# A change to a kernel

A Trainium2 kernel in Tile for eight cores. Each change is traced through the code before it is run; then its result is given, and at the end why.

## The inputs

From the reference program:

~~~python
D_MODEL = 1024
BATCH = 1
SEQ = 512
DEPTH = 2
N_MIXERS = 2
N_NSA_LAYERS = (DEPTH + 1) // 2
N_DIFF_LAYERS = DEPTH // 2
EPS = 1e-6
ROPE_THETA = 500000.0
ROT_FRACTION_DIV = 4
D_FF = 4 * D_MODEL
NEG_INF = -1e30
BIG = 1e9
NSA_HEAD_DIM = 64
NSA_HEADS = D_MODEL // NSA_HEAD_DIM
NSA_KV_GROUPS = 4
NSA_HPG = NSA_HEADS // NSA_KV_GROUPS
CMP_BLOCK = 32
CMP_STRIDE = 16
CMP_HIDDEN = 4 * NSA_HEAD_DIM
SLC_BLOCK = 64
SLC_TOPK = 16
WINDOW = 512
NSA_Q_BLOCK = 32
NSA_KV_WIDTH = NSA_KV_GROUPS * NSA_HEAD_DIM
NSA_IN_SPLITS = [NSA_HEADS * NSA_HEAD_DIM] + [NSA_KV_WIDTH] * 6 + [NSA_HEADS * 3]
NSA_IN_WIDTH = sum(NSA_IN_SPLITS)
DIFF_HEAD_DIM = 64
DIFF_HEADS = D_MODEL // (2 * DIFF_HEAD_DIM)
DIFF_IN_WIDTH = 3 * D_MODEL
ATTN_Q_BLOCK = 128
kernel_name = "hybrid_nsa_diffattn_sqrelu"
_drawn_inputs = setup_float32
def setup_float32(seed: int = 0) -> dict:
    key = jax.random.key(0)
    ks = list(jax.random.split(key, 24))
    nrm = lambda k, shape, s: jax.random.normal(k, shape, jnp.float32) * s
    LA, LB, hd = N_NSA_LAYERS, N_DIFF_LAYERS, NSA_HEAD_DIM
    return {
        "x": nrm(ks[0], (BATCH, SEQ, D_MODEL), 1.0),
        "attn_norm_g": 1.0 + nrm(ks[1], (DEPTH, D_MODEL), 0.02),
        "mlp_norm_g": 1.0 + nrm(ks[2], (DEPTH, D_MODEL), 0.02),
        "nsa_w_in": nrm(ks[3], (LA, D_MODEL, NSA_IN_WIDTH), D_MODEL ** -0.5),
        "nsa_ck_pos": nrm(ks[4], (LA, CMP_BLOCK, hd), 0.1),
        "nsa_ck_w1": nrm(ks[5], (LA, CMP_BLOCK * hd, CMP_HIDDEN), (CMP_BLOCK * hd) ** -0.5),
        "nsa_ck_w2": nrm(ks[6], (LA, CMP_HIDDEN, hd), CMP_HIDDEN ** -0.5),
        "nsa_cv_pos": nrm(ks[7], (LA, CMP_BLOCK, hd), 0.1),
        "nsa_cv_w1": nrm(ks[8], (LA, CMP_BLOCK * hd, CMP_HIDDEN), (CMP_BLOCK * hd) ** -0.5),
        "nsa_cv_w2": nrm(ks[9], (LA, CMP_HIDDEN, hd), CMP_HIDDEN ** -0.5),
        "nsa_w_out": nrm(ks[10], (LA, D_MODEL, D_MODEL), D_MODEL ** -0.5),
        "diff_w_in": nrm(ks[11], (LB, D_MODEL, DIFF_IN_WIDTH), D_MODEL ** -0.5),
        "diff_lq1": nrm(ks[12], (LB, DIFF_HEAD_DIM), 0.1),
        "diff_lk1": nrm(ks[13], (LB, DIFF_HEAD_DIM), 0.1),
        "diff_lq2": nrm(ks[14], (LB, DIFF_HEAD_DIM), 0.1),
        "diff_lk2": nrm(ks[15], (LB, DIFF_HEAD_DIM), 0.1),
        "diff_subln_g": 1.0 + nrm(ks[16], (LB, 2 * DIFF_HEAD_DIM), 0.02),
        "diff_w_out": nrm(ks[17], (LB, D_MODEL, D_MODEL), D_MODEL ** -0.5),
        "mlp_w_up": nrm(ks[18], (DEPTH, D_MODEL, D_FF), D_MODEL ** -0.5),
        "mlp_w_down": nrm(ks[19], (DEPTH, D_FF, D_MODEL), D_FF ** -0.5),
        "final_norm_g": 1.0 + nrm(ks[20], (D_MODEL,), 0.02),
    }
def setup_float32(seed=0):
    import zlib
    import numpy as np
    out = dict(_drawn_inputs(seed))
    spreads = {}
    factors = {'attn_norm_g': 4.751,
     'nsa_ck_pos': 8.0,
     'diff_lq1': 2.945,
     'diff_lq2': 200.0,
     'diff_lk2': 2.707,
     'diff_subln_g': 78.694,
     'final_norm_g': 25.757}
    for name, (base, spread) in spreads.items():
        noise = np.random.default_rng([zlib.crc32(name.encode()), seed]).standard_normal(out[name].shape)
        drawn = base * np.exp(spread * noise) if base else spread * noise
        out[name] = __import__('jax').numpy.asarray(drawn.astype(out[name].dtype))
    for name, factor in factors.items():
        out[name] = (out[name] * factor).astype(out[name].dtype)
    return out
def setup_inputs():
    return {k: jnp.asarray(v).astype(jnp.bfloat16) for k, v in setup_float32(0).items()}
~~~

## The kernel

This version passes the check below. Parts that the changes do not touch are left out, as marked.

~~~python
import math
import numpy as np
import ml_dtypes
from concourse import mybir, bass
from concourse.kernels.custom_comms.mesh import tile_mesh_allgather_device, tile_mesh_alltoall_device
AF = mybir.ActivationFunctionType
ALU = mybir.AluOpType
AX = mybir.AxisListType
BF = mybir.dt.bfloat16
F32 = mybir.dt.float32
F16 = mybir.dt.float16
G8 = [list(range(8))]
EPS = 1e-6
P = 128
NCMP = 31
LINIT = 0.8 - 0.6 * math.exp(-0.3 * 1)
def input_shard_spec():
    ax = ("core_a", "core_b", "hbm")
    return {"mlp_w_up": (None, None, ax), "mlp_w_down": (None, ax, None)}
def _rope_np(pos):
    inv = 1.0 / (500000.0 ** (np.arange(0, 16, 2, dtype=np.float32) / 16))
    ang = pos.astype(np.float32)[:, None] * inv[None, :].astype(np.float32)
    return np.cos(ang).T, np.sin(ang).T
def _tables(pos):
    c, s = _rope_np(pos)
    n = len(pos)
    C = np.ones((128, n), np.float32)
    S = np.zeros((128, n), np.float32)
    for b in (0, 64):
        C[b:b + 8] = c
        C[b + 8:b + 16] = c
        S[b:b + 8] = s
        S[b + 8:b + 16] = s
    return C, S
def _consts():
    I = np.eye(128, dtype=np.float32)
# ... lines 37 to 41 left out
    def dup(M, lo):
        o = np.zeros((128, 128), np.float32)
        blk = M[lo:lo + 64, lo:lo + 64]
        o[lo:lo + 64, 0:64] = blk
        o[lo:lo + 64, 64:128] = blk
        return o
    ones = np.ones((128, 128), np.float32)
    k = np.arange(128)
# ... lines 50 to 61 left out
    C, S = _tables(np.arange(512))
# ... lines 63 to 75 left out
    b16 = ("I", "maskq", "maskT", "ones", "NI", "cmq", "cmT")
    return [[(k, d[k]) for k in h16], [(k, d[k]) for k in b16]]
def kernel(tc, ins, outs):
    nc = tc.nc
# ... lines 80 to 82 left out
    for ti, (pl, npd) in enumerate(zip(parts, (np.float16, ml_dtypes.bfloat16))):
        offs, o = {}, 0
        for nm, a in pl:
            offs[nm] = (o, a.shape[1])
            o += a.shape[1]
        tabs.append((offs, o, nc.inline_tensor(np.concatenate([a for _, a in pl], 1).astype(npd), name=f"ktab{ti}")))
    import contextlib
    es = contextlib.ExitStack()
    with es:
        cp = es.enter_context(tc.sbuf_pool(name="cp", bufs=1))
        wp = es.enter_context(tc.sbuf_pool(name="wp", bufs=1))
        ap = es.enter_context(tc.sbuf_pool(name="ap", bufs=1))
        tp = es.enter_context(tc.sbuf_pool(name="tp", bufs=2))
        ps = es.enter_context(tc.psum_pool(name="ps", bufs=1))
        def mm(shape, dt=F32):
            return ps.tile(shape, dt, name="mm", tag="mm", bufs=4)
        def sc():
            return ps.tile([P, 512], F32, name="sc", tag="sc", bufs=4)
        ET = mybir.EngineType
# ... lines 102 to 106 left out
        xo = cp.tile([64, 1024], BF, name="xo")
        nc.sync.dma_start(out=xo[:], in_=x[0].rearrange("(c t) f -> c t f", c=2)[:, bass.ds(pid * 32, 32), :])
        csts = [cp.tile([P, tabs[ti][1]], dt, name=f"cst{ti}") for ti, dt in ((0, F16), (1, BF))]
        gbc = wp.tile([64, 1024], BF, name="gbc")
        nc.scalar.dma_start(out=gbc[:], in_=ins["attn_norm_g"][0:1, :].to_broadcast([64, 1024]))
        csplit = 6 * 128
        nc.sync.dma_start(out=csts[0][:, 0:csplit], in_=tabs[0][2][:, 0:csplit])
        def K(nm, ti=1):
            o, w = tabs[ti][0][nm]
            return csts[ti][:, o:o + w]
        def H(nm):
            return K(nm, 0)
        w_in = ins["nsa_w_in"][0].rearrange("(k p) c -> p k c", p=P)
        wq = wp.tile([P, 8, 128], BF, name="wq")
        wkv = wp.tile([P, 8, 3, 128], BF, name="wkv")
        wg = wp.tile([P, 8, 32], BF, name="wg")
# ... lines 123 to 125 left out
        def load_kv(i):
            s_, h_ = place[i]
            nc.sync.dma_start(out=wkv[:, :, s_, h_ * 64:(h_ + 1) * 64],
                              in_=w_in[:, :, bass.ds(grp * 64 + (1024 + 256 * i), 64)])
# ... lines 130 to 133 left out
        gb = cp.tile([P, 5, 8], F32, name="gb")
        gnat = cp.tile([64, 1024], BF, name="gnat")
        posn = cp.tile([32, 128], BF, name="posn")
        w1 = wp.tile([P, 32, 256], BF, name="w1", tag="w1")
        w2k = wp.tile([P, 2, 2, 64], BF, name="w2k")
        w2v = wp.tile([P, 2, 64], BF, name="w2v")
# ... lines 140 to 158 left out
        def bg_load(dst, src):
            i_ = nc.sync.dma_start(out=dst, in_=src)
            if len(queued) >= 2:
                tc.add_manual_dep(i_.ins, queued[-2].ins.name, mybir.DependencyInfo(mybir.DependencyClass.Sync, mybir.DependencyReason.SCHED_ONLY),
                                  reason="bounded outstanding loads")
            queued.append(i_)
        def bg_loads():
            for h in range(4):
                load_o(0, h)
            for h in range(2):
                load_up(0, h)
            for h in range(2):
                load_dn(0, h)
        def loads_1(i, src):
            if i == 0:
                load_after(wd[:, 0, 0, 0:1], src)
                for i in range(3):
                    bg_load(wd[:, :, i, :], dw[:, :, bass.ds(pid * 128 + 1024 * i, 128)])
                load_lam()
            elif i == 1:
                load_after(wo[1][:, 0, 0:1], src)
                for h in range(3):
                    load_o(1, h)
            elif i == 2:
                load_after(wo[1][:, 6, 0:1], src)
                load_o(1, 3)
                load_up(1, 0)
                load_up(1, 1)
            else:
                load_after(wdn[1][:, 0, 0:1], src)
                load_dn(1, 0)
                load_dn(1, 1)
        def load_lam():
            for i, nm in enumerate(("diff_lq1", "diff_lk1", "diff_lq2", "diff_lk2")):
                nc.sync.dma_start(out=lv[:, i, :], in_=ins[nm][0:1, :].to_broadcast([P, 64]))
            nc.sync.dma_start(out=gsub[:], in_=ins["diff_subln_g"][0].rearrange("(p o) -> p o", o=1))
        def load_after(ap, src):
            nc.vector.tensor_copy(ap, src)
        wo, wup, wdn = [], [], []
        for l in range(2):
            wo.append(wp.tile([P, 8, 1024], BF, name=f"wo{l}", tag="w1" if l else "wo0"))
            wup.append(wp.tile([P, 8, 512], BF, name=f"wup{l}"))
            wdn.append(wp.tile([P, 4, 1024], BF, name=f"wdn{l}"))
        wd = wp.tile([P, 8, 3, 128], BF, name="wd")
        def load_o(l, h):
            src = ins["nsa_w_out" if l == 0 else "diff_w_out"][0].rearrange("(k p) c -> p k c", p=P)
            ks = slice(h * 2, h * 2 + 2)
            bg_load(wo[l][:, ks], src[:, ks])
        def load_up(l, h):
            ks = slice(h * 4, h * 4 + 4)
            bg_load(wup[l][:, ks], ins["mlp_w_up"][l].rearrange("(k p) c -> p k c", p=P)[:, ks])
        def load_dn(l, h):
            ks = slice(h * 2, h * 2 + 2)
            bg_load(wdn[l][:, ks], ins["mlp_w_down"][l].rearrange("(k p) c -> p k c", p=P)[:, ks])
        dw = ins["diff_w_in"][0].rearrange("(k p) c -> p k c", p=P)
        lv = cp.tile([P, 4, 64], BF, name="lv")
        gsub = cp.tile([P, 1], BF, name="gsub")
        I = K("I")
        I16 = H("I")
        ones = K("ones")
        NI = K("NI")
        cmq = K("cmq").rearrange("p (q n) -> p q n", q=4)
        zz = cp.tile([P, 512], BF, name="zz")
        nc.vector.memset(zz[:], 0.0)
        def warm(n):
            w_ = mm([P, 512])
            for i in range(n):
                nc.tensor.matmul(w_[:], zz[:, 0:128], zz[:], start=True, stop=True)
        epst = cp.tile([P, 1], F32, name="epst")
        nc.vector.memset(epst[:], EPS)
        qT = ap.tile([P, 512], F16, name="qT")
        ksT = ap.tile([P, 512], F16, name="ksT")
        kwT = ap.tile([P, 512], F16, name="kwT")
        kvp = [ap.tile([P, 32, 16], F16, name=f"kvp{i}") for i in range(2)]
        vsb = ap.tile([P, 4, 2, 65], F16, name="vsb")
        nc.gpsimd.memset(vsb[:], 1.0)
        esg = ap.tile([P, 4, 6], F32, name="esg")
        kcT = ap.tile([P, 32], F16, name="kcT")
        vcs = ap.tile([32, 65], F16, name="vcs")
        nc.gpsimd.memset(vcs[:], 1.0)
        qT1 = ap.tile([P, 512], F16, name="qT1")
        kT1 = ap.tile([P, 512], F16, name="kT1")
        v1 = ap.tile([P, 4, 129], F16, name="v1")
        nc.gpsimd.memset(v1[:], 1.0)
        posT = cp.tile([P, 32], BF, name="posT")
        def rstd_of(dst, ss, n, eps):
            l_ = tp.tile(list(dst.shape), F32, name="lnv")
            nc.scalar.activation(l_[:], ss, AF.Ln, bias=eps, scale=1.0 / n)
            nc.scalar.activation(dst, l_[:], AF.Exp, scale=-0.5)
        def a2a(c, src, dst):
            tile_mesh_alltoall_device(tc, dst, src, replica_groups=G8, stream=f"s{c}")
        def ag(c, src, dst):
            tile_mesh_allgather_device(tc, dst, src, "R p f -> S p R f", replica_groups=G8, stream=f"s{c}")
        ha0 = []
        def stage0():
            warm(16)
            ss = tp.tile([64, 1], F32, name="ss0", bufs=1)
            junk = gnat
            s2 = tp.tile([64, 1], F32, name="ss1", bufs=1)
            nc.scalar.activation(junk[:, 0:544], xo[:, 0:544], AF.Square, accum_out=ss[:])
            nc.vector.scalar_tensor_tensor(junk[:, 544:], xo[:, 544:], 1.0, xo[:, 544:], ALU.mult, ALU.mult, accum_out=s2[:])
            nc.vector.tensor_scalar(s2[:], s2[:], 1.0 / 1024, EPS, ALU.mult, ALU.add)
            r = tp.tile([64, 1], F32, name="r0", bufs=1)
            rstd_of(r[:], ss[:], 1024, s2[:])
            hn = tp.tile([64, 1024], F16, name="hn", bufs=1)
            for f in range(2):
                fs = slice(f * 512, (f + 1) * 512)
                nc.vector.scalar_tensor_tensor(hn[:, fs], xo[:, fs], r[:], gbc[:, fs], ALU.mult, ALU.mult)
            pt = mm([P, 8, 64], F16)
            for ft in range(8):
                nc.tensor.transpose(pt[:, ft, :], hn[:, ft * 128:(ft + 1) * 128], I16[0:64, 0:64])
            warm(12)
            for c in range(2):
                hs = tp.tile([P, 8, 32], F16, name=f"hs{c}", bufs=1)
                eng = nc.vector.tensor_copy if c == 0 else nc.scalar.copy
                eng(hs[:], pt[:, :, c * 32:(c + 1) * 32])
                h_ = ap.tile([P, 8, 256], F16, name=f"hx{c}", tag=f"rx{c}", bufs=2)
                ag(c, hs[:].rearrange("p f t -> p (f t)"), h_[:])
                ha0.append(h_)
            h1 = hs[0:1].rearrange("p f t -> p (f t)")
            for dst, n in ((wkv[0:1, 0, 2, :], 128), (wkv[0:1, 0, 0, :], 128), (wg[0:1, 0, 0:1], 1), (posn[0:1, :], 128),
                           (csts[1][0:1, csplit1 - 1:csplit1 + 1], 2), (w2k[0:1, 0, :, 0], 2), (w2v[0:1, 0, 0:1], 1)):
                load_after(dst, h1[:, 0:n])
            load_after(w1[:, 0, 0:1], hs[:, 0, 0:1])
            load_after(gnat[0:5, 0:1], hs[0:5, 0, 0:1])
            loads_b()
            bg_loads()
        def rope_ab(src, cs, n, Ct="C", St="S"):
            a = tp.tile([P, 256], F16, name="ra")
            b = tp.tile([P, 256], F16, name="rb")
            nc.vector.tensor_tensor(a[:, 0:n], src, H(Ct)[:, cs:cs + n], ALU.mult)
            nc.vector.tensor_tensor(b[:, 0:n], src, H(St)[:, cs:cs + n], ALU.mult)
            return a, b
        def rope_mm(dst, a, b, Im, Rm, n):
            nc.tensor.matmul(dst, Im, a[:, 0:n], start=True, stop=False)
            nc.tensor.matmul(dst, Rm, b[:, 0:n], start=False, stop=True)
        def proj(lhs, ha, m=P):
            hv = ha[:].rearrange("p r (f t) -> p r f t", t=32)
            p_ = mm([P, 256])
            for k in range(8):
                nc.tensor.matmul(p_[0:m], lhs(k), hv[:, :, k, :], start=(k == 0), stop=(k == 7))
            return p_
        def proj0(c, early=False):
            cs = c * 256
            ha = ha0[c]
            def kvc():
                cpj = proj(lambda k: wkv[:, k, 0, :], ha)
                if c == 0:
                    posx()
                for i in range(2):
                    nc.vector.tensor_tensor(kvp[i][:, c * 16:(c + 1) * 16, :], cpj[:].rearrange("p (n j) -> p n j", j=16),
                                            posT[:, i * 16:(i + 1) * 16].unsqueeze(1).to_broadcast([P, 16, 16]), ALU.add)
            if early:
                kvc()
                yield
            qp = proj(lambda k: wq[:, k, :], ha)
            qa, qb = rope_ab(qp[:], cs, 256)
            yield
            kp = proj(lambda k: wkv[:, k, 1, :], ha)
            ka, kb = rope_ab(kp[:], cs, 256)
            q2 = mm([P, 256])
            rope_mm(q2[:], qa, qb, I16, H("R"), 256)
            nc.scalar.copy(qT[:, cs:cs + 256], q2[:])
            yield
            vp = proj(lambda k: wkv[:, k, 2, :], ha)
            vt = tp.tile([P, 256], F16, name="vt")
            nc.scalar.copy(vt[:], vp[:])
            k2 = mm([P, 2, 256])
            rope_mm(k2[:, 0, :], ka, kb, H("DIs"), H("DRs"), 256)
            rope_mm(k2[:, 1, :], ka, kb, H("DIw"), H("DRw"), 256)
            nc.scalar.copy(ksT[:, cs:cs + 256], k2[:, 0, :])
            nc.vector.tensor_copy(kwT[:, cs:cs + 256], k2[:, 1, :])
            yield
            if not early:
                kvc()
            vq = mm([P, 2, 128], F16)
            for t in range(2):
                nc.tensor.transpose(vq[:, t, :], vt[:, t * 128:(t + 1) * 128], I16)
            nc.scalar.copy(vsb[:, 2 * c:2 * c + 2, :, 0:64], vq[:].rearrange("p t (b d) -> p t b d", b=2))
            yield
            gp = mm([P, 256])
            hv = ha[:].rearrange("p r (f t) -> p r f t", t=32)
            for k in range(8):
                j = k % 4 * 32
                nc.tensor.matmul(gp[j:j + 32], wg[:, k, :], hv[:, :, k, :], start=(k < 4), stop=(k >= 4))
            z = tp.tile([P, 256], F16, name="z")
            nc.vector.tensor_copy(z[:], gp[:])
            yield
            gt = mm([P, 2, 8])
            for t in range(2):
                nc.tensor.matmul(gt[:, t, :], z[:, t * 128:(t + 1) * 128], H("SEL"), start=True, stop=True)
            eg = esg[:, 2 * c:2 * c + 2, :]
            nc.vector.tensor_scalar(eg, gt[:, :, 0:6], -1.0, 80.0, ALU.mult, ALU.min)
            nc.scalar.activation(eg, eg, AF.Exp)
            yield
        def consts():
            gps = mm([P, 8, 8], BF)
            for ft in range(8):
                nc.tensor.transpose(gps[:, ft, 0:5], gnat[0:5, ft * 128:(ft + 1) * 128], I[0:5, 0:5])
            nc.vector.tensor_copy(gb[:].rearrange("p g f -> p f g"), gps[:, :, 0:5])
            xp = mm([P, 8, 64], BF)
            for ft in range(8):
                nc.tensor.transpose(xp[:, ft, :], xo[:, ft * 128:(ft + 1) * 128], I[0:64, 0:64])
            for c in range(2):
                nc.scalar.copy(v8(xT[c]), xp[:, :, c * 32:(c + 1) * 32])
        def posx():
            pps = mm([P, 32], BF)
            nc.tensor.transpose(pps[:], posn[:], I[0:32, 0:32])
            nc.vector.tensor_copy(posT[:], pps[:])
        lam = cp.tile([P, 4], F32, name="lam")
        gsc = cp.tile([P, 1], F32, name="gsc")
        def lamx():
            lsum = cp.tile([P, 2], F32, name="lsum")
            lj = cp.tile([P, 64], F32, name="lj")
            for i in range(2):
                nc.vector.tensor_tensor(lj[:], lv[:, 2 * i, :], lv[:, 2 * i + 1, :], ALU.mult)
                nc.vector.reduce_sum(lsum[:, i:i + 1], lj[:], axis=AX.X)
            lex = cp.tile([P, 2], F32, name="lex")
            nc.scalar.activation(lex[:], lsum[:], AF.Exp)
            nc.vector.tensor_tensor(lam[:, 0:1], lex[:, 0:1], lex[:, 1:2], ALU.subtract)
            nc.vector.tensor_scalar(lam[:, 1:2], lam[:, 0:1], LINIT, -1.0, ALU.add, ALU.mult)
            nc.vector.tensor_scalar(gsc[:], gsub[:], 1.0 - LINIT, None, ALU.mult)
        def compress():
            hk = mm([P, 2, 32])
            hv = mm([P, 2, 32])
            for hf in range(2):
                for j in range(32):
                    src = kvp[0][:, 0:31, j] if j < 16 else kvp[1][:, 1:32, j - 16]
                    for (lo, dst) in ((0, hk), (64, hv)):
                        nc.tensor.matmul(dst[:, hf, 0:31], w1[lo:lo + 64, j, hf * 128:(hf + 1) * 128],
                                         src[lo:lo + 64], start=(j == 0), stop=(j == 31))
            X = tp.tile([P, 2, 2, 31], F32, name="gx", bufs=1)
            Y = tp.tile([P, 2, 2, 31], F32, name="gy", bufs=1)
            g = tp.tile([P, 2, 2, 31], F16, name="gk", bufs=1)
            nc.scalar.activation(Y[:, 0], hk[:, :, 0:31], AF.Square)
            nc.scalar.activation(Y[:, 1], hv[:, :, 0:31], AF.Square)
            nc.vector.tensor_copy(X[:, 0], hk[:, :, 0:31])
            nc.vector.tensor_copy(X[:, 1], hv[:, :, 0:31])
            fl = lambda t: t[:].rearrange("p a b n -> p (a b n)")
            X_, Y_ = fl(X), fl(Y)
            nc.vector.tensor_scalar(Y_, Y_, 0.044715, 1.0, ALU.mult, ALU.add)
            nc.vector.tensor_tensor(Y_, Y_, X_, ALU.mult)
            nc.vector.tensor_scalar(Y_, Y_, -2.0 * math.sqrt(2.0 / math.pi), 40.0, ALU.mult, ALU.min)
            yield
            nc.scalar.activation(Y_, Y_, AF.Exp)
            nc.scalar.activation(Y_, Y_, AF.Ln, bias=1.0)
            nc.scalar.activation(Y_, Y_, AF.Exp, scale=-1.0)
            yield
            nc.vector.tensor_tensor(fl(g), X_, Y_, ALU.mult)
            yield
            kc = mm([P, 32])
            for hf in range(2):
                nc.tensor.matmul(kc[:, 0:31], w2k[:, hf, :, :].rearrange("p a d -> p (a d)"), g[:, 0, hf, :],
                                 start=(hf == 0), stop=(hf == 1))
            a, b = rope_ab(kc[:, 0:31], 0, 31, "Cc", "Sc")
            vc = mm([32, 64])
            for hf in range(2):
                nc.tensor.matmul(vc[0:31, :], g[:, 1, hf, :], w2v[:, hf, :], start=(hf == 0), stop=(hf == 1))
            nc.scalar.copy(vcs[0:31, 0:64], vc[0:31, :])
            yield
            kc2 = mm([P, 32])
            rope_mm(kc2[:, 0:31], a, b, I16, H("R"), 31)
            nc.vector.tensor_copy(kcT[:, 0:31], kc2[:, 0:31])
            yield
        def S1(q_, k_, qt):
# ... lines 424 to 430 left out
            for h in range(2):
                lo = h * 64
                nc.tensor.matmul(s[h][:, (nk - 1) * 128:nk * 128], q_[lo:lo + 64, qs], k_[lo:lo + 64, qs], start=True, stop=False)
            for h in range(2):
                nc.tensor.matmul(s[h][:, (nk - 1) * 128:nk * 128], I, K("maskq"), start=False, stop=True)
            mx = tp.tile([P, 2], F32, name="mx", bufs=3)
            dg = tp.tile([P, 2, 128], BF, name="dg", bufs=3)
            for h in range(2):
                nc.vector.reduce_max(mx[:, h:h + 1], s[h][:, 0:nk * 128], axis=AX.X)
                nc.vector.tensor_scalar(dg[:, h, :], NI, mx[:, h:h + 1], None, ALU.mult)
            return dg
        def S2(q_, k_, dg, qt):
            nk = qt + 1
            s = [sc(), sc()]
            qs = slice(qt * 128, (qt + 1) * 128)
            pT = tp.tile([P, 2, 512], F16, name="pT", bufs=3)
            for kt in range(nk):
                ks = slice(kt * 128, (kt + 1) * 128)
                for h in range(2):
                    lo = h * 64
                    nc.tensor.matmul(s[h][:, ks], k_[lo:lo + 64, ks], q_[lo:lo + 64, qs], start=(kt == 0), stop=False)
            ks = slice((nk - 1) * 128, nk * 128)
            for h in range(2):
                nc.tensor.matmul(s[h][:, ks], I, K("maskT"), start=False, stop=False)
            for h in range(2):
                nc.tensor.matmul(s[h][:, 0:nk * 128].rearrange("p (k q) -> p k q", q=128), ones,
                                 dg[:, h, :].unsqueeze(1).to_broadcast([P, nk, 128]), start=False, stop=True)
                nc.scalar.activation(pT[:, h, 0:nk * 128], s[h][:, 0:nk * 128], AF.Exp, scale=0.125)
            return pT
        oT = [ap.tile([P, 256], F16, name=f"oT{c}") for c in range(2)]
        osw = [ap.tile([P, 4, 64], F16, name=f"osw{q}") for q in range(4)]
        def scale_o(dst, o, nq, egs):
            den = tp.tile([P, 4], F32, name="den")
            nc.vector.tensor_scalar(den[:], o[:, :, 64], 1e-30, None, ALU.max)
            d2 = den[:].rearrange("p (a h) -> p a h", h=2)
            for a_, eg in enumerate(egs):
                nc.vector.scalar_tensor_tensor(d2[:, a_, :], eg, 1.0, d2[:, a_, :], ALU.add, ALU.mult)
            nc.vector.reciprocal(den[:], den[:])
            nc.vector.tensor_tensor(dst, o[:, :, 0:64], den[:].unsqueeze(2).to_broadcast([P, 4, 64]), ALU.mult)
        def gate(qt, i):
            return esg[:, qt, :].rearrange("p (h b) -> p b h", b=3)[:, i, :]
        def attn_sw(qts):
            us = [(qt, b) for qt in qts for b in range(2)]
            n = len(us)
            ngs, pts, os_ = {}, {}, {}
            kk = (ksT, kwT)
            for i in range(n + 2):
                if i < n:
                    qt, b = us[i]
                    ngs[i] = S1(qT, kk[b], qt)
                if 1 <= i <= n:
                    qt, b = us[i - 1]
                    pts[i - 1] = S2(qT, kk[b], ngs[i - 1], qt)
                if i >= 2:
                    qt, b = us[i - 2]
                    if b == 0:
                        os_[qt] = mm([P, 4, 65])
                    o = os_[qt]
                    for h in range(2):
                        for kt in range(qt + 1):
                            nc.tensor.matmul(o[:, b * 2 + h, :], pts[i - 2][:, h, kt * 128:(kt + 1) * 128], vsb[:, kt, b, :], start=(kt == 0), stop=(kt == qt))
                    if b == 1:
                        scale_o(osw[qt][:], o, 2, [gate(qt, 1), gate(qt, 2)])
                yield
        def attn_cmp(c):
            cs = slice(c * 256, (c + 1) * 256)
            s = [sc(), sc()]
            for q in range(2):
                qs = slice((2 * c + q) * 128, (2 * c + q + 1) * 128)
                for h in range(2):
                    lo = h * 64
                    nc.tensor.matmul(s[h][:, q * 32:q * 32 + 31], qT[lo:lo + 64, qs], kcT[lo:lo + 64, 0:31], start=True, stop=False)
                for h in range(2):
                    nc.tensor.matmul(s[h][:, q * 32:q * 32 + 31], I, cmq[:, 2 * c + q, 0:31], start=False, stop=True)
            mx = tp.tile([P, 2, 2], F32, name="mxc", bufs=1)
            dg = tp.tile([P, 2, 256], BF, name="dgc", bufs=1)
            for h in range(2):
                nc.vector.reduce_max(mx[:, h, :], s[h][:, 0:64].rearrange("p (q n) -> p q n", n=32)[:, :, 0:31], axis=AX.X)
                for q in range(2):
                    nc.vector.tensor_scalar(dg[:, h, q * 128:(q + 1) * 128], NI, mx[:, h, q:q + 1], None, ALU.mult)
            yield
            s = [sc(), sc()]
            for h in range(2):
                lo = h * 64
                nc.tensor.matmul(s[h][0:31, 0:256], kcT[lo:lo + 64, 0:31], qT[lo:lo + 64, cs], start=True, stop=False)
            for h in range(2):
                lo = h * 64
                nc.tensor.matmul(s[h][0:31, 0:256], I[lo:lo + 64, lo:lo + 31], K("cmT")[lo:lo + 64, cs], start=False, stop=False)
            for h in range(2):
                nc.tensor.matmul(s[h][0:31, 0:256], ones[:, 0:31], dg[:, h, :], start=False, stop=True)
            pc = tp.tile([32, 2, 256], F16, name="pc")
            for h in range(2):
                nc.scalar.activation(pc[0:31, h, :], s[h][0:31, 0:256], AF.Exp, scale=0.125)
            yield
            o = mm([P, 4, 65])
            for q in range(2):
                for h in range(2):
                    nc.tensor.matmul(o[:, q * 2 + h, :], pc[0:31, h, q * 128:(q + 1) * 128], vcs[0:31, :], start=True, stop=True)
            oc = tp.tile([P, 4, 64], F16, name="oc")
            scale_o(oc[:], o, 2, [gate(2 * c, 0), gate(2 * c + 1, 0)])
            yield
            op_ = mm([P, 256])
            for q in range(2):
                ow = osw[2 * c + q]
                for i, src in enumerate((ow[:, 0:2, :], ow[:, 2:4, :], oc[:, 2 * q:2 * q + 2, :])):
                    nc.tensor.matmul(op_[:, q * 128:(q + 1) * 128], src.rearrange("p h d -> p (h d)"), I16, start=(i == 0), stop=(i == 2))
            nc.scalar.copy(oT[c][:], op_[:])
            yield
        def a2a_o(l, c, src):
            r = ap.tile([P, 8, 32], F16, name=f"or{l}{c}")
            a2a(c, src[:].rearrange("p (s t) -> p s t", s=8), r[:])
            return r
        xT = [ap.tile([P, 256], BF, name=f"xT{c}") for c in range(2)]
        v8 = lambda t: t[:].rearrange("p (f t) -> p f t", t=32)
        def outproj(l, c, orr, xres, res):
            z = mm([P, 256])
            for k in range(8):
                if k == 4:
                    yield
                for j in range(4):
                    nc.tensor.matmul(z[j * 32:(j + 1) * 32], orr[:, k, :], wo[l][:, k, j * 256:(j + 1) * 256], start=(k == 0), stop=(k == 7))
            zs = tp.tile([P, 256], F16, name="zs")
            nc.scalar.copy(zs[:], z[:])
            yield
            zt = mm([P, 2, 128], F16)
            for i in range(2):
                nc.tensor.transpose(zt[:, i, :], zs[:, i * 128:(i + 1) * 128], I16)
            xr = ap.tile([P, 256], F32, name=f"xr{l}{c}")
            q4 = lambda t: t[:].rearrange("p (j i t) -> p i j t", i=2, t=32)
            nc.vector.tensor_tensor(q4(xr), zt[:].rearrange("p i (j t) -> p i j t", t=32), q4(xres), ALU.add)
            xg = gmul(xr, 2 + l, BF, "xg")
            xa = ap.tile([P, 8, 256], BF, name=f"xa{l}{c}", tag=f"rx{c}", bufs=2)
            ag(c, xg[:], xa[:])
            if l == 0 and c == 0:
                loads_1(1, xg[:, 0:1])
            sq = square(xr)
            res += [xr, xa]
            yield
            p_ = sumsq(sq)
            r2 = ap.tile([P, 32], F32, name=f"r2{l}{c}")
            nc.vector.tensor_scalar(r2[:], p_[:], 1.0 / 1024, EPS, ALU.mult, ALU.add)
            nc.vector.reciprocal(r2[:], r2[:])
            res.append(r2)
            yield
        def square(xr):
            sq = tp.tile([P, 256], BF, name="sq", bufs=3)
            nc.scalar.activation(sq[:], xr[:], AF.Square)
            return sq
        def sumsq(sq):
            p_ = mm([P, 32])
            for ft in range(8):
                nc.tensor.matmul(p_[:], ones, sq[:, ft * 32:(ft + 1) * 32], start=(ft == 0), stop=(ft == 7))
            return p_
        def gmul(xr, gi, dt, name):
            xg = tp.tile([P, 256], dt, name=name)
            nc.vector.tensor_tensor(v8(xg), v8(xr), gb[:, gi, :].unsqueeze(2).to_broadcast([P, 8, 32]), ALU.mult)
            return xg
        def up(l, c, xa, res):
            xv = xa[:].rearrange("p r (f t) -> p r f t", t=32)
            uT = ap.tile([P, 4, 256], BF, name=f"uT{l}{c}", tag=f"uT{c}")
            res.append(uT)
            for ff in range(4):
                up_ = mm([P, 256])
                for k in range(8):
                    nc.tensor.matmul(up_[:], wup[l][:, k, ff * 128:(ff + 1) * 128], xv[:, :, k, :], start=(k == 0), stop=(k == 7))
                u = tp.tile([P, 256], F32, name="u")
                nc.scalar.activation(u[:], up_[:], AF.Relu)
                nc.vector.tensor_tensor(uT[:, ff, :], u[:], up_[:], ALU.mult)
                yield
        def down_tile(l, ft, uT, dst, e):
            yp = mm([P, 256])
            for k in range(4):
                nc.tensor.matmul(yp[:], wdn[l][:, k, ft * 128:(ft + 1) * 128], uT[:, k, :], start=(k == 0), stop=(k == 3))
            (nc.vector.tensor_copy if e else nc.scalar.copy)(dst, yp[:].rearrange("p (s t) -> p s t", t=32))
        def down(l, c, uT, res):
            ys = ap.tile([P, 8, 8, 32], BF, name=f"ys{l}{c}", tag=f"ys{c}")
            for f2 in range(4):
                for fi in range(2):
                    ft = f2 * 2 + fi
                    down_tile(l, ft, uT, ys[:, :, ft, :], fi)
                yield
            yr = ap.tile([P, 8, 256], BF, name=f"yr{l}{c}", tag=f"yr{c}")
            a2a(c, ys[:].rearrange("p s f t -> p s (f t)"), yr[:])
            if l == 0 and c == 0:
                loads_1(3, ys[:, 0, 0, 0:1])
            res.append(yr)
        def mlp_sum(l, c, yr, r2, xr):
            sp = mm([P, 256])
            for r in range(8):
                nc.tensor.matmul(sp[:], I, yr[:, r, :], start=(r == 0), stop=(r == 7))
            t = tp.tile([P, 256], F32, name="yt")
            nc.vector.tensor_tensor(v8(t), sp[:].rearrange("p (f t) -> p f t", t=32), r2[:].unsqueeze(1).to_broadcast([P, 8, 32]), ALU.mult)
            x2 = ap.tile([P, 256], F32, name=f"x2{l}{c}")
            nc.vector.tensor_tensor(x2[:], t[:], xr[:], ALU.add)
            return x2
        def normed(xr, gi, name, dt, out, perm=False):
            sq = square(xr)
            xg = gmul(xr, gi, F32, "xgf")
            yield
            p_ = sumsq(sq)
            r = tp.tile([P, 32], F32, name="rn")
            rstd_of(r[:], p_[:], 1024, epst[:])
            h = tp.tile([P, 256], dt, name=name)
            if perm:
                hv_ = h[:].rearrange("p (i f t) -> p f i t", i=2, t=32)
                xv_ = xg[:].rearrange("p (f i t) -> p f i t", i=2, t=32)
                for i in range(2):
                    nc.vector.tensor_tensor(hv_[:, :, i], xv_[:, :, i], r[:].unsqueeze(1).to_broadcast([P, 4, 32]), ALU.mult)
            else:
                nc.vector.tensor_tensor(v8(h), v8(xg), r[:].unsqueeze(1).to_broadcast([P, 8, 32]), ALU.mult)
            out.append(h)
        def h1x(c, x2, res):
            o = []
            yield from normed(x2, 1, "h1", F16, o)
            ha = ap.tile([P, 8, 256], F16, name=f"ha{c}", tag=f"rx{c}", bufs=2)
            ag(c, o[0][:], ha[:])
            res.append(ha)
            yield
        def proj1(c, ha):
            cs = c * 256
            ab_ = []
            for i in range(2):
                qp = proj(lambda k: wd[:, k, i, :], ha)
                ab_.append(rope_ab(qp[:], cs, 256))
                yield
            vp = proj(lambda k: wd[:, k, 2, :], ha)
            vt = tp.tile([P, 256], F16, name="vt")
            nc.scalar.copy(vt[:], vp[:])
            for i, dst in ((0, qT1), (1, kT1)):
                q2 = mm([P, 256])
                rope_mm(q2[:], *ab_[i], I16, H("R"), 256)
                (nc.scalar.copy if i == 0 else nc.vector.tensor_copy)(dst[:, cs:cs + 256], q2[:])
            yield
            vq = mm([P, 2, 128], F16)
            for t in range(2):
                nc.tensor.transpose(vq[:, t, :], vt[:, t * 128:(t + 1) * 128], I16)
            nc.vector.tensor_copy(v1[:, 2 * c:2 * c + 2, 0:128], vq[:])
            yield
        oT1 = [ap.tile([P, 256], F16, name=f"oT1{c}") for c in range(2)]
        def attn1(c):
            us = [2 * c, 2 * c + 1]
            n = 2
            ngs, pts, on_ = {}, {}, {}
            for i in range(n + 3):
                if i < n:
                    ngs[i] = S1(qT1, kT1, us[i])
                if 1 <= i <= n:
                    pts[i - 1] = S2(qT1, kT1, ngs[i - 1], us[i - 1])
                if 2 <= i < n + 2:
                    qt = us[i - 2]
                    pT = pts[i - 2]
                    o = mm([P, 2, 129])
                    for h in range(2):
                        for kt in range(qt + 1):
                            nc.tensor.matmul(o[:, h, :], pT[:, h, kt * 128:(kt + 1) * 128], v1[:, kt, :], start=(kt == 0), stop=(kt == qt))
                    rd = tp.tile([P, 2], F32, name="rd")
                    nc.vector.reciprocal(rd[:, 1:2], o[:, 1, 128:129])
                    nc.vector.scalar_tensor_tensor(rd[:, 0:1], rd[:, 1:2], o[:, 0, 128:129], lam[:, 1:2], ALU.mult, ALU.mult)
                    o1s = tp.tile([P, 128], F32, name="t1")
                    nc.vector.tensor_scalar(o1s[:], o[:, 1, 0:128], rd[:, 0:1], None, ALU.mult)
                    od = tp.tile([P, 128], F32, name="od")
                    nc.vector.tensor_tensor(od[:], o[:, 0, 0:128], o1s[:], ALU.add)
                    junk = tp.tile([P, 128], F32, name="junk2")
                    ss = tp.tile([P, 1], F32, name="ss2")
                    nc.scalar.activation(junk[:], od[:], AF.Square, accum_out=ss[:])
                    ed = tp.tile([P, 2], F32, name="ed")
                    nc.vector.tensor_copy(ed[:, 0:1], o[:, 0, 128:129])
                    nc.vector.scalar_tensor_tensor(ed[:, 1:2], ed[:, 0:1], EPS, ed[:, 0:1], ALU.mult, ALU.mult)
                    r = tp.tile([P, 1], F32, name="r2d")
                    rstd_of(r[:], ss[:], 128, ed[:, 1:2])
                    on = tp.tile([P, 128], F16, name="on")
                    nc.vector.tensor_scalar(on[:], od[:], r[:], None, ALU.mult)
                    on_[qt] = on
                if i >= 3:
                    qt = us[i - 3]
                    op_ = mm([P, 128], F16)
                    nc.tensor.transpose(op_[:], on_[qt][:], I16)
                    nc.vector.tensor_scalar(oT1[c][:, (qt % 2) * 128:(qt % 2 + 1) * 128], op_[:], gsc[:], None, ALU.mult)
                yield
        I32 = cp.tile([P, P], F32, name="I32")
        def down_halves(l, c, uT, res):
            for i in range(2):
                ys = ap.tile([P, 8, 4, 32], BF, name=f"yh{c}{i}")
                for g in range(2):
                    for fi in range(2):
                        down_tile(l, 2 * (2 * g + fi) + i, uT, ys[:, :, 2 * g + fi, :], fi)
                    if g == 1:
                        yr = ap.tile([P, 8, 128], BF, name=f"yrh{c}{i}")
                        a2a(c ^ i, ys[:].rearrange("p s f t -> p s (f t)"), yr[:])
                        res.append(yr)
                    yield
        def final(c, yr, r2, xr):
            sqs, xgs = [], []
            v4 = lambda t: t[:].rearrange("p (f t) -> p f t", t=32)
            xv = xr[:].rearrange("p (f i t) -> p i f t", i=2, t=32)
            gv = gb[:, 4, :].rearrange("p (f i) -> p i f", i=2)
            for i in range(2):
                sp = mm([P, 128])
                for r in range(8):
                    nc.tensor.matmul(sp[:], I, yr[i][:, r, :], start=(r == 0), stop=(r == 7))
                t = tp.tile([P, 256], F32, name="yt")[:, 0:128]
                nc.vector.tensor_tensor(v4(t), sp[:].rearrange("p (f t) -> p f t", t=32), r2[:].unsqueeze(1).to_broadcast([P, 4, 32]), ALU.mult)
                nc.vector.tensor_tensor(v4(t), v4(t), xv[:, i], ALU.add)
                sq = tp.tile([P, 4, 4, 32], BF, name="sq4")
                t_ = [v4(t)[:, 2 * j:2 * j + 2].unsqueeze(2).to_broadcast([P, 2, 4, 32]) for j in range(2)]
                nc.scalar.activation(sq[:, 0:2], t_[0], AF.Square)
                nc.vector.tensor_tensor(sq[:, 2:4], t_[1], t_[1], ALU.mult)
                xg = tp.tile([P, 256], F32, name="xgf")[:, 0:128]
                nc.vector.tensor_tensor(v4(xg), v4(t), gv[:, i].unsqueeze(2).to_broadcast([P, 4, 32]), ALU.mult)
                sqs.append(sq)
                xgs.append(xg)
                yield
            pt = mm([P, 2, 128])
            nc.tensor.transpose(pt[:, 0, :], xgs[0][:], I32[:])
            p_ = mm([P, 1])
            for i in range(2):
                for f in range(4):
                    nc.tensor.matmul(p_[:], sqs[i][:, f].rearrange("p a t -> p (a t)"), ones[:, 0:1],
                                     start=(i + f == 0), stop=(i + f == 4))
            nc.tensor.transpose(pt[:, 1, :], xgs[1][:], I32[:])
            rn = tp.tile([P, 1], F32, name="rn4")
            rstd_of(rn[:], p_[:], 1024, epst[:])
            fo = tp.tile([P, 256], BF, name="fo")
            nc.vector.tensor_scalar(fo[:, 128:256], pt[:, 1, :], rn[:], None, ALU.mult)
            nc.scalar.activation(fo[:, 0:128], pt[:, 0, :], AF.Copy, scale=rn[:])
            nh = 1 + c
            for h in range(nh):
                oa = ap.tile([P, 8, 256], BF, name=f"oa{c}{h}", tag=f"rx{c}", bufs=2)
                hp = slice(h * 64, h * 64 + P // nh)
                ag(h if c else 2, fo[hp, :], oa[hp])
                for fl in range(2 * h, 2 * h + 4 // nh):
                    src = oa[fl * 32:(fl + 1) * 32]
                    dst = out[0, c * 256:(c + 1) * 256, fl * 256:(fl + 1) * 256].rearrange("(r t) d -> t r d", t=32)
                    eng = nc.scalar if c == 1 and fl % 2 else nc.sync
                    eng.dma_start(out=dst, in_=src)
            yield
        def drain(g):
            for _ in g:
                pass
        def weave(*gs):
            gs = list(gs)
            while gs:
                for g in list(gs):
                    try:
                        next(g)
                    except StopIteration:
                        gs.remove(g)
        A, B = 0, 1
        def seq(*items):
            for it in items:
                g, n = it if isinstance(it, tuple) else (it, 1)
                if callable(g):
                    g()
                    continue
                for _ in range(n):
                    next(g, None)
        ors = {}
        def send_o(l, c, src):
            ors[l, c] = a2a_o(l, c, src)
            if l == 0:
                loads_1(2 * c, src[:, 0:1])
        def finish(g, fn=None):
            drain(g)
            if fn:
                fn()
        W = lambda n: (lambda: warm(n))
        rA, rB, uA, uB, yA, yB = [], [], [], [], [], []
        hA, hB = [], []
        stage0()
        pA, pB, swA, swB, cA, cB = proj0(A), proj0(B, True), attn_sw([0, 1]), attn_sw([2, 3]), attn_cmp(A), attn_cmp(B)
        cp_ = compress()
        seq((pA, 4), swA, pA, pB, swA, pA, pB, swA, W(2), cp_, swA, cp_, cp_, pB, cp_, swA, cp_, W(1), swA, pB, cA,
            pB, pB, W(1), cA, consts, cA, swB, W(1), cA)
        drain(swA)
        drain(cA)
        send_o(0, A, oT[A])
        drain(pB)
        oA = outproj(0, A, ors[0, A], xT[A], rA)
        seq(swB, W(1), cB, swB, W(1), (oA, 2), W(1), oA, swB, cB, W(1), oA, cB, swB, W(2), swB, W(3))
        drain(swB)
        gA = up(0, A, rA[1], uA)
        seq(gA, cB, gA)
        drain(cB)
        send_o(0, B, oT[B])
        drain(gA)
        lamx()
        nc.vector.tensor_copy(I32[:], I)
        dA = down(0, A, uA[0], yA)
        oB = outproj(0, B, ors[0, B], xT[B], rB)
        seq(dA, (oB, 2), dA, oB, dA, oB, (dA, 4))
        gB = up(0, B, rB[1], uB)
        drain(gB)
        x2A = mlp_sum(0, A, yA[0], rA[2], rA[0])
        nA = h1x(A, x2A, hA)
        dB = down(0, B, uB[0], yB)
        seq(nA, dB, nA)
        drain(dB)
        pA = proj1(A, hA[0])
        seq(W(2), (pA, 2))
        x2B = mlp_sum(0, B, yB[0], rB[2], rB[0])
        nB = h1x(B, x2B, hB)
        a1A, a1B = attn1(A), attn1(B)
        seq(nB, pA, nB, pA, a1A, W(2), a1A, W(2), a1A, W(2))
        pB = proj1(B, hB[0])
        seq(pB, a1A, pB, pB, a1A)
        drain(a1A)
        send_o(1, A, oT1[A])
        seq(W(1))
        for t in (rA, rB, uA, uB, yA, yB):
            t.clear()
        oA = outproj(1, A, ors[1, A], x2A, rA)
        seq(pB)
        drain(pB)
        seq(a1B, (oA, 2), a1B, oA, a1B, oA, W(2))
        drain(oA)
        gA = up(1, A, rA[1], uA)
        seq(gA, gA, a1B, gA, gA)
        drain(a1B)
        send_o(1, B, oT1[B])
        dA = down_halves(1, A, uA[0], yA)
        oB = outproj(1, B, ors[1, B], x2B, rB)
        seq((dA, 2), (oB, 2), dA, oB, oB, dA)
        fA = final(A, yA, rA[2], rA[0])
        seq(fA)
        gB = up(1, B, rB[1], uB)
        drain(gB)
        dB = down_halves(1, B, uB[0], yB)
        seq(fA, (dB, 1), fA, (dB, 3))
        seq(W(4))
        fB = final(B, yB, rB[2], rB[0])
        seq(fB, W(3))
        drain(fB)
~~~

## The check

Each version is built for the chip and then run in the instruction-level simulator with its race detector on. The run must end, and the outputs must be finite and agree with the reference within bounds. A version can fail by a data race, a semaphore race, a deadlock, NaN or inf, wrong values, a read of memory that it has not written, or a refusal by the build. The simulator fills memory that was never written with NaN and refuses most reads of bytes that still belong to an earlier tile. Tile gives a tile its slot at its first write; tiles of one tag take their slots in the order in which the code first writes them, while other ready work may be reordered; a deadlock over slots is found when the kernel is built.

## Change 1, to the kernel above

~~~diff
--- before.py
+++ after.py
@@ -602,48 +602,32 @@
             for k in range(4):
                 nc.tensor.matmul(yp[:], wdn[l][:, k, ft * 128:(ft + 1) * 128], uT[:, k, :], start=(k == 0), stop=(k == 3))
             (nc.vector.tensor_copy if e else nc.scalar.copy)(dst, yp[:].rearrange("p (s t) -> p s t", t=32))
-        def down(l, c, uT, res):
-            ys = ap.tile([P, 8, 8, 32], BF, name=f"ys{l}{c}", tag=f"ys{c}")
-            for f2 in range(4):
-                for fi in range(2):
-                    ft = f2 * 2 + fi
-                    down_tile(l, ft, uT, ys[:, :, ft, :], fi)
+        iv = lambda t: t[:].rearrange("p (f i t) -> p i f t", i=2, t=32)
+        def half_sum(i, yr, r2, xr, dst):
+            sp = mm([P, 128])
+            for r in range(8):
+                nc.tensor.matmul(sp[:], I, yr[i][:, r, :], start=(r == 0), stop=(r == 7))
+            t = tp.tile([P, 256], F32, name="yt")[:, 0:128].rearrange("p (f t) -> p f t", t=32)
+            nc.vector.tensor_tensor(t, sp[:].rearrange("p (f t) -> p f t", t=32), r2[:].unsqueeze(1).to_broadcast([P, 4, 32]), ALU.mult)
+            nc.vector.tensor_tensor(dst, t, iv(xr)[:, i], ALU.add)
+        def h1x(c, yr, r2, xr, res, x2s):
+            x2 = ap.tile([P, 256], F32, name=f"x20{c}")
+            x2s[c] = x2
+            sq = tp.tile([P, 256], BF, name="sq", bufs=3)
+            xg = tp.tile([P, 256], F32, name="xgf")
+            gv = gb[:, 1, :].rearrange("p (f i) -> p i f", i=2)
+            for i in range(2):
+                half_sum(i, yr, r2, xr, iv(x2)[:, i])
+                nc.scalar.activation(iv(sq)[:, i], iv(x2)[:, i], AF.Square)
+                nc.vector.tensor_tensor(iv(xg)[:, i], iv(x2)[:, i], gv[:, i].unsqueeze(2).to_broadcast([P, 4, 32]), ALU.mult)
                 yield
-            yr = ap.tile([P, 8, 256], BF, name=f"yr{l}{c}", tag=f"yr{c}")
-            a2a(c, ys[:].rearrange("p s f t -> p s (f t)"), yr[:])
-            if l == 0 and c == 0:
-                loads_1(3, ys[:, 0, 0, 0:1])
-            res.append(yr)
-        def mlp_sum(l, c, yr, r2, xr):
-            sp = mm([P, 256])
-            for r in range(8):
-                nc.tensor.matmul(sp[:], I, yr[:, r, :], start=(r == 0), stop=(r == 7))
-            t = tp.tile([P, 256], F32, name="yt")
-            nc.vector.tensor_tensor(v8(t), sp[:].rearrange("p (f t) -> p f t", t=32), r2[:].unsqueeze(1).to_broadcast([P, 8, 32]), ALU.mult)
-            x2 = ap.tile([P, 256], F32, name=f"x2{l}{c}")
-            nc.vector.tensor_tensor(x2[:], t[:], xr[:], ALU.add)
-            return x2
-        def normed(xr, gi, name, dt, out, perm=False):
-            sq = square(xr)
-            xg = gmul(xr, gi, F32, "xgf")
-            yield
             p_ = sumsq(sq)
             r = tp.tile([P, 32], F32, name="rn")
             rstd_of(r[:], p_[:], 1024, epst[:])
-            h = tp.tile([P, 256], dt, name=name)
-            if perm:
-                hv_ = h[:].rearrange("p (i f t) -> p f i t", i=2, t=32)
-                xv_ = xg[:].rearrange("p (f i t) -> p f i t", i=2, t=32)
-                for i in range(2):
-                    nc.vector.tensor_tensor(hv_[:, :, i], xv_[:, :, i], r[:].unsqueeze(1).to_broadcast([P, 4, 32]), ALU.mult)
-            else:
-                nc.vector.tensor_tensor(v8(h), v8(xg), r[:].unsqueeze(1).to_broadcast([P, 8, 32]), ALU.mult)
-            out.append(h)
-        def h1x(c, x2, res):
-            o = []
-            yield from normed(x2, 1, "h1", F16, o)
+            h = tp.tile([P, 256], F16, name="h1")
+            nc.vector.tensor_tensor(v8(h), v8(xg), r[:].unsqueeze(1).to_broadcast([P, 8, 32]), ALU.mult)
             ha = ap.tile([P, 8, 256], F16, name=f"ha{c}", tag=f"rx{c}", bufs=2)
-            ag(c, o[0][:], ha[:])
+            ag(c, h[:], ha[:])
             res.append(ha)
             yield
         def proj1(c, ha):
@@ -710,14 +694,16 @@
         I32 = cp.tile([P, P], F32, name="I32")
         def down_halves(l, c, uT, res):
             for i in range(2):
-                ys = ap.tile([P, 8, 4, 32], BF, name=f"yh{c}{i}")
+                ys = ap.tile([P, 8, 4, 32], BF, name=f"yh{l}{c}{i}", tag=f"yh{c}{i}")
                 for g in range(2):
                     for fi in range(2):
                         down_tile(l, 2 * (2 * g + fi) + i, uT, ys[:, :, 2 * g + fi, :], fi)
                     if g == 1:
-                        yr = ap.tile([P, 8, 128], BF, name=f"yrh{c}{i}")
+                        yr = ap.tile([P, 8, 128], BF, name=f"yrh{l}{c}{i}", tag=f"yrh{c}{i}")
                         a2a(c ^ i, ys[:].rearrange("p s f t -> p s (f t)"), yr[:])
                         res.append(yr)
+                        if l == 0 and c == 0 and i == 1:
+                            loads_1(3, ys[:, 0, 0, 0:1])
                     yield
         def final(c, yr, r2, xr):
             sqs, xgs = [], []
@@ -799,38 +785,36 @@
         stage0()
         pA, pB, swA, swB, cA, cB = proj0(A), proj0(B, True), attn_sw([0, 1]), attn_sw([2, 3]), attn_cmp(A), attn_cmp(B)
         cp_ = compress()
-        seq((pA, 4), swA, pA, pB, swA, pA, pB, swA, W(2), cp_, swA, cp_, cp_, pB, cp_, swA, cp_, W(1), swA, pB, cA,
-            pB, pB, W(1), cA, consts, cA, swB, W(1), cA)
+        seq((pA, 4), swA, pA, pB, swA, pA, pB, swA, W(2), (cp_, 3), pB, cp_, swA, cp_, W(1), swA, pB, cA,
+            pB, pB, W(1), cA, consts, cA, swB, W(2), cA)
         drain(swA)
         drain(cA)
         send_o(0, A, oT[A])
         drain(pB)
         oA = outproj(0, A, ors[0, A], xT[A], rA)
-        seq(swB, W(1), cB, swB, W(1), (oA, 2), W(1), oA, swB, cB, W(1), oA, cB, swB, W(2), swB, W(3))
+        seq(swB, W(1), cB, swB, W(1), (oA, 2), W(1), oA, swB, cB, W(1), oA, cB, swB, W(2))
+        gA = up(0, A, rA[1], uA)
+        seq(gA, swB, gA, cB)
         drain(swB)
-        gA = up(0, A, rA[1], uA)
-        seq(gA, cB, gA)
         drain(cB)
         send_o(0, B, oT[B])
-        drain(gA)
+        dA = down_halves(0, A, uA[0], yA)
+        oB = outproj(0, B, ors[0, B], xT[B], rB)
+        seq(gA, W(2), (oB, 2), gA, oB, dA, oB, (dA, 4))
         lamx()
         nc.vector.tensor_copy(I32[:], I)
-        dA = down(0, A, uA[0], yA)
-        oB = outproj(0, B, ors[0, B], xT[B], rB)
-        seq(dA, (oB, 2), dA, oB, dA, oB, (dA, 4))
         gB = up(0, B, rB[1], uB)
-        drain(gB)
-        x2A = mlp_sum(0, A, yA[0], rA[2], rA[0])
-        nA = h1x(A, x2A, hA)
-        dB = down(0, B, uB[0], yB)
-        seq(nA, dB, nA)
+        x2 = {}
+        nA = h1x(A, yA, rA[2], rA[0], hA, x2)
+        seq((gB, 3), nA, nA, gB, nA)
+        dB = down_halves(0, B, uB[0], yB)
         drain(dB)
         pA = proj1(A, hA[0])
-        seq(W(2), (pA, 2))
-        x2B = mlp_sum(0, B, yB[0], rB[2], rB[0])
-        nB = h1x(B, x2B, hB)
+        seq(W(1), (pA, 2))
+        nB = h1x(B, yB, rB[2], rB[0], hB, x2)
         a1A, a1B = attn1(A), attn1(B)
-        seq(nB, pA, nB, pA, a1A, W(2), a1A, W(2), a1A, W(2))
+        seq(nB, nB, pA, nB, pA, a1A, W(2), a1A, W(2), a1A, W(2))
+        x2A, x2B = x2[A], x2[B]
         pB = proj1(B, hB[0])
         seq(pB, a1A, pB, pB, a1A)
         drain(a1A)
~~~

### Trace

1. Hunks in order.
 - Hunk 1 removes `down`, `mlp_sum`, `normed` and the old `h1x`. It adds `iv`, `half_sum` (PSUM tag `mm`, `[P,128]`; tp tag `yt`) and a new `h1x` (tiles `x20{c}`, `sq`, `xgf`, `rn`, `h1`, and `ha{c}` under tag `rx{c}`).
 - Hunk 2 gives `down_halves` names per layer with tags `yh{c}{i}` and `yrh{c}{i}`, and adds `loads_1(3, ...)` for l=0, c=0, i=1.
 - Hunk 3 changes the schedule: step counts of `swA`, `cp_`, `swB`, `gA`, `oB`, `dA`, `gB`, `nA`, `nB`, the place of `lamx()` and `I32`, and `x2A`/`x2B` taken from a dict.

2. `half_sum` index check. `down_halves` writes feature tile `2 * (2 * g + fi) + i` into slot `2 * g + fi` of half i. For i=0 the slots 0..3 hold tiles 0, 2, 4, 6; for i=1 they hold 1, 3, 5, 7. `iv` splits a 256-wide row as `(f i t)` and takes i, so `iv(xr)[:, i]` also names tiles i, 2+i, 4+i, 6+i. `gv` splits the 8 gains as `(f i)` and matches. `sq` and `xg` are therefore filled in the normal order that `sumsq` and `v8` read. `yr[i][:, r, :]` is `[P,128]`, and `sp` is `[P,128]` F32, 512 bytes, inside one bank. The layout agrees.

3. Operands of the new instructions. The VectorE multiply in `half_sum` takes `sp` from PSUM and `r2` from SBUF, one PSUM tensor input. The add takes two SBUF inputs, both starting at partition 0. The Square ACTIVATE reads SBUF F32 and writes SBUF BF. The accumulation group over r opens with `start=(r == 0)` and ends at r=7, alone in its `mm` tile. Nothing illegal there.

4. Tags and space. Do `yh{c}{i}` and `yrh{c}{i}`, with one slot each, get blocked? Layer 0 writes them, its all-to-all reads `ys`, and `half_sum` reads `yr` in `h1x`, all before layer 1 `down_halves` is issued. So the reuse follows the readers in code order. Space falls: `ys0`, `ys1`, `yr0`, `yr1` at 8·8·32·2 = 4096 bytes each go away, 16384 bytes per partition, while `yh`/`yrh` existed before. `sq`, `xgf`, `yt`, `h1` keep shape and dtype.

5. First schedule line. The generators need their yield counts.
 - `proj0`: 6 steps (the early form has 7).
 - `compress`: 5 steps.
 - `attn_cmp`: 4 steps: max, exponent, `oc`, then `op_`.
 - `attn_sw([0, 1])`: `us` has 4 units, n=4, `for i in range(n + 2)` gives i = 0..5, so 6 steps.
 In `attn_sw`, `if i >= 2` handles unit i−2, and `if b == 1: scale_o(osw[qt][:], ...)` is the only writer of `osw`. Unit 1 (qt=0, b=1) comes at i=3, step 4. Unit 3 (qt=1, b=1) comes at i=5, step 6. So `osw[1]` is first written in step 6 of `swA`.

6. How many `swA` steps does the old line issue? `(pA, 4), swA, pA, pB, swA, pA, pB, swA, W(2), cp_, swA, cp_, cp_, pB, cp_, swA, cp_, W(1), swA` holds six. All six precede the first `cA`, and `osw[0]` and `osw[1]` are complete by then.

7. How many in the new line? `(pA, 4), swA, pA, pB, swA, pA, pB, swA, W(2), (cp_, 3), pB, cp_, swA, cp_, W(1), swA, pB, cA`.
 - 1 after `(pA, 4)`, running i=0;
 - 2 after `pA, pB`, i=1;
 - 3 after the next `pA, pB`, i=2;
 - 4 after `cp_`, i=3, which writes `osw[0]`;
 - 5 after `W(1)`, i=4, handling unit 2 (qt=1, b=0), which only opens `os_[1]` and does not scale.
 The rest of the line, `pB, pB, W(1), cA, consts, cA, swB, W(2), cA`, contains `swB` but no `swA`. The sixth step is left to `drain(swA)` after the `seq` returns.

8. Does any `cA` step in that line need `osw[1]`? The `cA` entries are: after `pB` (step 1), after `W(1)` (step 2), after `consts` (step 3), after `W(2)` (step 4). Step 4 of `attn_cmp(0)` runs `for q in range(2): ow = osw[2 * c + q]`, with c=0: q=0 takes `osw[0]`, q=1 takes `osw[1]`. For q=1 the matmuls read `ow[:, 0:2, :]` and `ow[:, 2:4, :]` into `op_`. The code then copies `op_` to `oT[0]`. At that point no instruction has written `osw1`; `scale_o` for it is issued one statement later by `drain(swA)`.

9. Can scheduling repair the order? Dependencies are recorded in the order the code traces accesses, so a read traced first becomes, at best, something the later write must follow. `osw1` is a tile of its own in `ap` with no earlier writer, and a tile receives its slot only at its first write. The read therefore names bytes that were never written under that name. `swA` cannot be pulled ahead as a producer. The same bytes would flow to `oT[0]`, then to `send_o(0, A, oT[A])`.

10. Other counts in the line. `cp_`: 3 + 1 + 1 = 5, so `kcT` is written before the first `cA`; `vcs` is written in step 4. `pA` receives 4 + 1 + 1 = 6, so `esg` of chunk 0 exists for `gate`. These hold.

11. The B side, for the same question. `swB` runs once in the first line, four times in the second `seq`, and a sixth time in `seq(gA, swB, gA, cB)`. `cB` takes three steps before that and its fourth only after the sixth `swB`. Both `osw[2]` and `osw[3]` are written before `cB` reads them. The fault is confined to A.

12. Remaining schedule. `oA` has four steps, so `rA[1]` exists for `up`. `gA` gets 2 + 2 = 4 steps, all of `uT` before the first `dA`; `uA[0]` was appended at its first step. `dA` gets 1 + 4, ending after `yA` has two entries. `gB` gets 3 + 1, then `down_halves(0, B, ...)` drains. `nA` and `nB` each get 3 steps, so `hA[0]`, `hB[0]`, `x2[A]` and `x2[B]` exist when indexed. `lamx()` still precedes `attn1`, and `loads_1(0)` with `load_lam` is triggered at `send_o(0, A)`, earlier. The `load_after` for `wdn[1]` reads `ys` of half 1 after both of its groups were written.

13. Weighing. One fault was found, and it is certain on every schedule: the fourth `cA` reads `osw[1]` before `swA`'s sixth step first writes it. The forecast is a failure by a read of memory that was never written. If such bytes were read instead of refused, the NaN fill would travel through `op_`; that is the later effect of the same read.

Verdict before the run: it reads memory that it has not written, or goes out of bounds (chance of passing: 3 in 100).

### Result

The version read memory that it had not written, or went out of bounds.

~~~text
concourse.bass_interp.WorkerFailure: Worker process crashed during simulation: 1 (exit code 1), 2 (exit code 1), 3 (exit code 1), 4 (exit code 1), 5 (exit code 1), 6 (exit code 1), 7 (exit code 1), 8 (exit code 1)
Worker 1 raised RuntimeError: Attempt to read data for sbuf tensor osw1_169 (id: 48) accessed memory that's uninitialized
(The other workers' errors are in this exception's `raised`, and on stderr.)
~~~

## Trying a fix

Steps 7 and 8 found it: `osw1_169` is `osw[1]`. On all 8 workers the fourth `cA` reads it before the sixth `swA` step writes it. One `swA` is missing; before the first `cA`, as previously, it also closes `os_[1]` early.

~~~diff
--- before.py
+++ after.py
@@ -786,5 +786,5 @@
         pA, pB, swA, swB, cA, cB = proj0(A), proj0(B, True), attn_sw([0, 1]), attn_sw([2, 3]), attn_cmp(A), attn_cmp(B)
         cp_ = compress()
-        seq((pA, 4), swA, pA, pB, swA, pA, pB, swA, W(2), (cp_, 3), pB, cp_, swA, cp_, W(1), swA, pB, cA,
+        seq((pA, 4), swA, pA, pB, swA, pA, pB, swA, W(2), (cp_, 3), pB, cp_, swA, cp_, W(1), swA, pB, swA, cA,
             pB, pB, W(1), cA, consts, cA, swB, W(2), cA)
         drain(swA)
~~~

Six `swA` steps now precede every `cA`, so both `osw[0]` and `osw[1]` are written before `op_` is built. The added step takes no new PSUM tile and finishes `os_[1]` sooner, so slot pressure falls. `drain(swA)` becomes empty, and the B side already has six `swB` steps before the fourth `cB`. What remains is a hidden fault in the new layer 0 halves: their reused `yh`/`yrh` slots and crossed streams. Chance of passing: 88 in 100.

The patched version passed the check.

The run confirms the cure in the simulator: every write of `osw[1]` now comes before its reader, and the reused `yh`/`yrh` slots and crossed streams passed with it. The patched version was not run on a chip. Before the fourth `cA` was the latest place; putting the step before the first gives up the chance to weave it between `cA` steps, and keeps the rest of the change.

## Why change 1 failed

The rule that decides is that a matmul's read needs an earlier write in the code's order; that a read of unwritten memory fails comes from the stated check. Before the change, six `swA` steps ahead of the first `cA` protected the read. A chip would be harmed too: by the code the matmuls consume whatever bytes lie there, and `oT[0]` carries them into the all-to-all (not run).

The trace in hindsight. The cause named was the real one. Steps 7 and 8 decided it.

Step 1 is false where it counts `cp_`, `swB`, `gA`, `oB` and `gB` among the changed step counts: with their drains, `cp_` stays at 5 steps, `gA`, `oB` and `gB` at 4 and `swB` at 6 in total; their placement changes.

Recounted as right: 6 yields of `proj0` (7 early), 5 of `compress`, 4 of `attn_cmp`, 16384 bytes saved. The later schedule, layout and tag reuse of steps 2 to 4, 11 and 12 agree with the pass of the patched version, within the simulator.

To carry over. When a change removes or moves `next` steps of hand-woven generators, recount the step in which each tile is first written and check that it is issued before the consumer's reading step; a later `drain` does not help.
